# A change to a kernel

A Trainium2 kernel in raw Bass. Each change is traced through the code before it is run; then its result is given, and at the end why.

## The inputs

From the reference program:

~~~python
D_MODEL = 1024
BATCH = 1
SEQ = 512
DEPTH = 1
HEAD_DIM = 64
A_Q_HEADS = 6
A_KV_HEADS = 2
A_GROUPS = A_Q_HEADS // A_KV_HEADS
B_Q_HEADS = 6
B_KV_HEADS = 2
B_GROUPS = B_Q_HEADS // B_KV_HEADS
M_HEADS = 4
N_MEM = 256
GRID_W = 64
Q_BLOCK = 128
WINDOW = 128
ROPE_THETA = 10000.0
N_BRANCHES = 3
N_EXPERTS = 32
TOP_K = 4
D_EXPERT = D_MODEL
SWIGLU_ALPHA = 1.702
SWIGLU_LIMIT = 7.0
MOE_BLOCK = 128
EPS = 1e-6
A_Q = A_Q_HEADS * HEAD_DIM
A_KV = A_KV_HEADS * HEAD_DIM
B_Q = B_Q_HEADS * HEAD_DIM
B_KV = B_KV_HEADS * HEAD_DIM
M_Q = M_HEADS * HEAD_DIM
GATE_W = N_BRANCHES * D_MODEL
IN_WIDTH = A_Q + 2 * A_KV + B_Q + 2 * B_KV + M_Q + GATE_W
kernel_name = "hybrid_gated_gqa_window_memory_moe_encoder"
_drawn_inputs = setup_inputs
def setup_inputs(seed: int = 0) -> dict:
    key = jax.random.key(seed)
    ks = jax.random.split(key, 24)
    f32 = jnp.float32
    w = lambda k, shape, fan_in: jax.random.normal(k, shape, f32) * fan_in ** -0.5
    gain = lambda k, shape: 1.0 + 0.02 * jax.random.normal(k, shape, f32)
    small = lambda k, shape, sc: sc * jax.random.normal(k, shape, f32)
    L = DEPTH
    return {
        "x": jax.random.normal(ks[0], (BATCH, SEQ, D_MODEL), f32),
        "mem": jax.random.normal(ks[1], (BATCH, N_MEM, D_MODEL), f32),
        "norm_mix": gain(ks[2], (L, D_MODEL)),
        "w_in": w(ks[3], (L, D_MODEL, IN_WIDTH), D_MODEL),
        "q_norm_a": gain(ks[4], (L, HEAD_DIM)),
        "k_norm_a": gain(ks[5], (L, HEAD_DIM)),
        "sink_b": small(ks[6], (L, B_Q_HEADS), 0.5),
        "norm_mem": gain(ks[7], (L, D_MODEL)),
        "w_mem_kv": w(ks[8], (L, D_MODEL, 2 * M_Q), D_MODEL),
        "w_branch_a": w(ks[9], (L, A_Q, D_MODEL), A_Q),
        "w_branch_b": w(ks[10], (L, B_Q, D_MODEL), B_Q),
        "w_branch_m": w(ks[11], (L, M_Q, D_MODEL), M_Q),
        "w_out": w(ks[12], (L, D_MODEL, D_MODEL), D_MODEL),
        "norm_ffn": gain(ks[13], (L, D_MODEL)),
        "w_router": w(ks[14], (L, D_MODEL, N_EXPERTS), D_MODEL),
        "b_router": small(ks[15], (L, N_EXPERTS), 0.01),
        "w_gate_up": w(ks[16], (L, N_EXPERTS, D_MODEL, 2 * D_EXPERT), D_MODEL),
        "b_gate_up": small(ks[17], (L, N_EXPERTS, 2 * D_EXPERT), 0.02),
        "w_down": w(ks[18], (L, N_EXPERTS, D_EXPERT, D_MODEL), D_EXPERT),
        "b_down": small(ks[19], (L, N_EXPERTS, D_MODEL), 0.02),
        "norm_final": gain(ks[20], (D_MODEL,)),
    }
def setup_inputs(seed=0):
    import zlib
    import numpy as np
    out = dict(_drawn_inputs(seed))
    spreads = {}
    factors = {'norm_mix': 3.018,
     'q_norm_a': 6.422,
     'k_norm_a': 7.023,
     'sink_b': 61.576,
     'norm_mem': 5.471,
     'b_gate_up': 18.361,
     'b_down': 21.312,
     'norm_final': 8.678,
     'norm_ffn': 4.428,
     'b_router': 6.634}
    for name, (base, spread) in spreads.items():
        noise = np.random.default_rng([zlib.crc32(name.encode()), seed]).standard_normal(out[name].shape)
        drawn = base * np.exp(spread * noise) if base else spread * noise
        out[name] = __import__('jax').numpy.asarray(drawn.astype(out[name].dtype))
    for name, factor in factors.items():
        out[name] = (out[name] * factor).astype(out[name].dtype)
    return out
~~~

## The kernel

This version passes the check below. Parts that the changes do not touch are left out, as marked.

~~~python
from contextlib import ExitStack
import numpy as np
import concourse.bass as bass
from concourse import mybir
ALU = mybir.AluOpType
ACT = mybir.ActivationFunctionType
AX_X = mybir.AxisListType.X
F32 = mybir.dt.float32
F32R = mybir.dt.float32r
BF16 = mybir.dt.bfloat16
I32 = mybir.dt.int32
U32 = mybir.dt.uint32
P = 128
D = 1024
SEQ = 512
TB = SEQ // P
KD = D // P
N_MEM = 256
MB = N_MEM // P
HD = 64
N_Q = 6
GROUPS = 3
M_HEADS = 4
GRID_W = 64
EPS = 1e-6
SCALE = HD ** -0.5
MASKED = -1e30
N_EXP = 32
TOP_K = 4
ALPHA = 1.702
LIMIT = 7.0
SLOTS = 96
MAX_JOBS = (SEQ * TOP_K + N_EXP * (SLOTS - 1)) // SLOTS + 1
MOST_BLOCKS = -(-SEQ // SLOTS)
MIN_PAIRS = SEQ * TOP_K // SLOTS // 2
NJ = MAX_JOBS + MAX_JOBS % 2 + 1
QA, KA, VA = 0, 384, 512
QB, KB, VB = 640, 1024, 1152
QM, GATES = 1280, 1536
COLS = 512
UNIT = KD * COLS
W_ROPE = 4 * TB * HD
CONST_W = 3 * P + 8 + 2 * P
def constants():
    pos = np.arange(SEQ, dtype=np.int32)
    def cos_sin(p, d):
        inv = np.float32(10000.0) ** (-np.arange(0, d, 2, dtype=np.float32) / np.float32(d))
        ang = p.astype(np.float32)[:, None] * inv[None, :].astype(np.float32)
        c, s = np.cos(ang), np.sin(ang)
        return np.concatenate([c, c], 1), np.concatenate([-s, s], 1)
# ... lines 51 to 63 left out
    before = (p[:, None] < p[None, :]).astype(np.float32)
# ... lines 65 to 70 left out
    def __init__(self, eng, sem, start=0):
        self.eng, self.sem, self.n = eng, sem, start
    def inc(self, ins):
        ins.then_inc(self.sem, 1)
        self.n += 1
    def link(self, ins):
        self.inc(ins)
        self.eng.wait_ge(self.sem, self.n)
def encoder_kernel(nc, x, mem, norm_mix, w_in, q_norm_a, k_norm_a, sink_b, norm_mem, w_mem_kv,
# ... lines 80 to 82 left out
    with ctx:
        KIB = 1024
        base = -(-nc.sbuf_base // 32) * 32
        ctx.enter_context(nc.sbuf_tensor("whole_sbuf", [P, (nc.sbuf_usable_end - base - 64) // 4], F32))
        def sb(name, shape, dt, at):
            return nc.alloc_sbuf_tensor_at(name, shape, dt, offset=base + at)
        def sem(name):
            return ctx.enter_context(nc.semaphore(name))
# ... lines 91 to 126 left out
        def small(name, shape, dt):
            nonlocal at
            t = sb(name, shape, dt, at)
            size = int(np.prod(shape[1:])) * (2 if dt == BF16 else 4)
            at += -(-size // 32) * 32
            return t
# ... lines 133 to 160 left out
        before = small("before", [P, P], F32)
# ... lines 162 to 190 left out
        at_hi = sb("at_hi", [P, KD, SLOTS], F32R, 176 * KIB)
        at_lo = sb("at_lo", [P, KD, SLOTS], F32R, 180 * KIB)
        g_sb = sb("g_sb", [SLOTS, COLS], F32, 184 * KIB)
        sg_sb = sb("sg_sb", [SLOTS, COLS], F32, 186 * KIB)
        act_sb = sb("act_sb", [SLOTS, COLS], F32, 188 * KIB)
        y_sb = sb("y_sb", [SLOTS, D], F32, 190 * KIB)
        slot_hot = sb("slot_hot", [P, TB, SLOTS], F32, 194 * KIB)
        at = 196 * KIB
        place_job = small("place_job", [P, TB, NJ], F32)
        gate_job = small("gate_job", [P, TB, NJ], F32)
        job_hot_b = small("job_hot_b", [96, NJ], BF16)
        expert_b = small("expert_b", [96, 2, SLOTS], BF16)
        slot_rhs = small("slot_rhs", [P, TB, 4], F32)
        slot_miss = small("slot_miss", [SLOTS, 2], F32)
        slot_row = small("slot_row", [SLOTS, 2], I32)
        slot_gate = small("slot_gate", [SLOTS, 2], F32)
        job_table = small("job_table", [1, 2, 64], I32)
        table_end = small("table_end", [1, 1], F32)
        mark_sb = small("mark_sb", [1, 1], F32)
        assert at <= 200 * KIB
        xf = sb("xf", [P, TB, D], F32, 96 * KIB)
        final_gain = sb("final_gain", [P, D], F32, 112 * KIB)
        final_stat = sb("final_stat", [P, 4, TB], F32, 206 * KIB + 1824)
        f_ss, f_ms, f_rt, f_rstd = (final_stat[:, n, :] for n in range(4))
        ps = ctx.enter_context(nc.psum_tensor("ps", [P, 8, 512], F32))
        h2_rows = nc.dram_tensor("h2_rows", (SEQ + SLOTS, D), F32).ap()
        x_rows = nc.dram_tensor("x_rows", (SEQ + SLOTS, D), F32).ap()
        x_in = [sem(f"x_in{t}") for t in range(TB)]
        mem_in = sem("mem_in")
        const_in = sem("const_in")
        gains_in = sem("gains_in")
# ... lines 222 to 246 left out
        gemm_ps = sem("gemm_ps")
# ... lines 248 to 298 left out
        slot_ready = sem("slot_ready")
        moe_chain = sem("moe_chain")
        xg_in = [sem(f"xg_in{i}") for i in range(2)]
        xt_ps = sem("xt_ps")
        xt_hi_done = sem("xt_hi_done")
        xt_lo_done = sem("xt_lo_done")
        g_ready = sem("g_ready")
        sg_ready = sem("sg_ready")
        act_clamped = sem("act_clamped")
        act_ready = sem("act_ready")
        at_ps = sem("at_ps")
        at_hi_done = sem("at_hi_done")
        at_lo_done = sem("at_lo_done")
        y_ready = sem("y_ready")
        added = sem("added")
        marked = sem("marked")
        xf_in = [sem(f"xf_in{t}") for t in range(TB)]
        fgain_in = sem("fgain_in")
        fsq_done = sem("fsq_done")
        fms_ready = sem("fms_ready")
        frt_ready = sem("frt_ready")
        out_ready = sem("out_ready")
        out_done = sem("out_done")
        w_in_k = w_in[0].rearrange("(k p) n -> p k n", p=P)
        w_kv_k = w_mem_kv[0].rearrange("(k p) n -> p k n", p=P)
        w_out_k = w_out[0].rearrange("(k p) n -> p k n", p=P)
        def kview(t, k, n):
            return t[:, 0:k * n].rearrange("p (k n) -> p k n", k=k)
        def unit_parts(u):
            r = kview(raw[u % 2], KD, COLS)
            if u < 3:
                return [(r, w_in_k[:, :, u * COLS:(u + 1) * COLS])]
# ... lines 331 to 343 left out
        UNITS = 18
        BANK = [0 if u == 3 else 4 * (u % 2) for u in range(18)]
        UNIT_K = [KD] * 4 + [KD, 3, KD, 3, KD, 2] * 2 + [KD, KD]
        UNIT_TB = [TB, TB, TB, MB] + [TB] * 14
        GEMMS = [0]
# ... lines 349 to 354 left out
        def halves(u):
            mid = (UNIT_K[u] + 1) // 2
            return ((0, mid), (mid, UNIT_K[u]))
        def split_high(act, u):
            if u >= 2:
                act.wait_ge(gemm_ps, GEMMS[u - 1])
            for a, b in halves(u):
                act.wait_ge(*((first_in, 16) if u == a == 0 else (raw_in[u % 2], RAW_BASE[u])))
                nc.scalar.activation(wh[u % 2][:, a * COLS:b * COLS], raw[u % 2][:, a * COLS:b * COLS],
                                     ACT.Copy).then_inc(wh_done, 1)
        def split_low(dve, u, parts=(0, 1)):
            for n in parts:
                a, b = halves(u)[n]
                dve.wait_ge(wh_done, 2 * u + n + 1)
                nc.vector.tensor_tensor(wl[u % 2][:, a * COLS:b * COLS], raw[u % 2][:, a * COLS:b * COLS],
                                        wh[u % 2][:, a * COLS:b * COLS].bitcast(F32), ALU.subtract).then_inc(wl_done, 1)
        HEADS = [("a", GROUPS * g + j, g, j) for g in range(2) for j in range(GROUPS)]
        HEADS += [("m", m // 2 + GROUPS * (m % 2), m % 2, 6 + m // 2) for m in range(M_HEADS)]
        HEADS += [("b", GROUPS * g + j, g, GROUPS + j) for g in range(2) for j in range(GROUPS)]
        NH = len(HEADS)
        FIRST = {n: "amb".index(HEADS[n][0]) for n in range(NH) if n == 0 or HEADS[n][0] != HEADS[n - 1][0]}
        FIRST_B = M_HEADS + N_Q
        WIDTH = {"m": N_MEM, "a": SEQ, "b": 3 * P}
        PAIRS = (GROUPS, M_HEADS // 2, GROUPS)
        PREP_BANKS = [0, 4, 7, 11]
        PREP_LOW = [0, 4, 7, 11]
        PREP_HIGH = [0, 3, 5, 8]
        def window(qb):
            lo, hi = max(qb - 1, 0), min(qb + 2, TB)
            return lo, hi, lo - (qb - 1)
        wgu = w_gate_up[0].rearrange("e (k p) n -> e p k n", p=P)
        wdn = w_down[0].rearrange("e (k p) n -> e p k n", p=P)
        PARTS, HALF = 12, UNIT // 2
        RAW_SLOTS, SPLIT_SLOTS = 8, 6
        LEAD = 4
        def expert_part(e, p):
            c, f = p // 2, p % 2
            if c < 4:
                n = (c % 2) * D + (c // 2) * COLS
                return wgu[e, :, 4 * f:4 * f + 4, n:n + COLS]
            k = 4 * (c - 4) + 2 * f
            return wdn[e, :, k:k + 2, :]
        def half_of(ring, m, slots):
            m = m % slots
            return ring[m // 2][:, (m % 2) * HALF:(m % 2 + 1) * HALF]
        def raw_part(m):
            t = half_of(raw, m, RAW_SLOTS)
            return t.rearrange("p (k n) -> p k n", n=COLS if m % PARTS < 8 else D)
        POOL_PARTS = (1, 5, 9)
        DVE_PARTS = tuple(p for p in range(PARTS) if p not in POOL_PARTS)
        W1, G1 = 2 * UNITS, GEMMS[UNITS]
        def wait_low(eng, i, m):
            for parts, done, start in ((POOL_PARTS, wl_pool, LEAD - 2), (DVE_PARTS, wl_done, W1 - LEAD + 2)):
                if m % PARTS in parts:
                    eng.wait_ge(done, i * (2 * len(parts)) + (start + m // PARTS * len(parts) + parts.index(m % PARTS) + 1))
        def wait_raw(eng, i, m):
            eng.wait_ge(part_in[m % RAW_SLOTS], i * 48 + 16 * (m // RAW_SLOTS + 1))
        CHAIN, FIRST_CHAIN = 3, 1
        block = ctx.enter_context(nc.Block())
        @block.sync
        def _(sp):
# ... lines 416 to 418 left out
            def load_unit(u):
                if u >= 2:
                    sp.wait_ge(wl_done, 2 * (u - 1))
                for dst, src in unit_parts(u):
                    sp.dma_start(dst, src).then_inc(raw_in[u % 2], 16)
# ... lines 424 to 434 left out
            for u in range(2, UNITS):
                load_unit(u)
                if u == 5:
                    sp.wait_ge(gemm_ps, GEMMS[4])
                    sp.dma_start(rope_b[:].rearrange("p a t d -> p (a t d)"), rope[:, W_ROPE // 2:]).then_inc(rope_b_in, 16)
            sp.wait_ge(y_ps, NH)
            sp.dma_start(ffn_gain[:], norm_ffn.to_broadcast([P, D])).then_inc(router_in, 16)
            sp.wait_ge(gemm_ps, GEMMS[16])
            sp.dma_start(router_w[:], w_router[0].rearrange("(k p) e -> p k e", p=P)).then_inc(router_in, 16)
            sp.dma_start(router_b[:], b_router[0].rearrange("(e a) -> e a", a=1)).then_inc(router_in, 16)
# ... lines 445 to 459 left out
            for t in range(TB):
                sp.wait_ge(x2_done, TB + t + 1)
                sp.dma_start(x_rows[t * P:(t + 1) * P, :], x2[:, t, :]).then_inc(rows_out, 16)
                sp.wait_ge(h2_done, t + 1)
                sp.dma_start(h2_rows[t * P:(t + 1) * P, :], h2[:, t, :]).then_inc(rows_out, 16)
            def load_part(e, i, m):
                if m >= RAW_SLOTS:
                    wait_low(sp, i, m - RAW_SLOTS)
                sp.dma_start(raw_part(m), expert_part(e, m % PARTS)).then_inc(part_in[m % RAW_SLOTS], 16)
# ... lines 469 to 487 left out
            sp.dma_start(final_gain[:], norm_final.rearrange("(a n) -> a n", a=1).to_broadcast([P, D])).then_inc(fgain_in, 16)
            sp.wait_ge(added, pairs_but_one * 32 + 48)
            for t in range(TB):
                sp.dma_start(xf[:, t, :], x_rows[t * P:(t + 1) * P, :]).then_inc(xf_in[t], 16)
            for t in range(TB):
                sp.wait_ge(out_ready, t + 1)
# ... lines 494 to 496 left out
        def _(act):
# ... lines 498 to 516 left out
            def take_mem():
                for q in range(KD // 2):
                    act.wait_ge(tr_ps, KD + q + 1)
                    for k in (2 * q, 2 * q + 1):
                        ins = nc.scalar.activation(mem_hi[:, k, :], ps[:, 4 + q, (k % 2) * N_MEM:(k % 2 + 1) * N_MEM], ACT.Identity,
                                                   scale=gains[:, KD + k:KD + k + 1])
                    ins.then_inc(h_hi_done, 1)
            def take_proj(u, pieces, row=0):
                for t in range(UNIT_TB[u]):
                    if u == 0 and t == 2:
                        take_mem()
                    act.wait_ge(gemm_ps, GEMMS[u] + t + 1)
                    for dst, a, b in pieces(t):
                        src, n = ps[:, BANK[u] + t, a:b], b - a
                        if n == N_Q * HD:
                            dst = dst.rearrange("p (j g d) -> p g j d", g=2, d=HD)
                            src = src.rearrange("p (g j d) -> p g j d", g=2, d=HD)
                        ins = nc.scalar.activation(dst, src, ACT.Copy, scale=row_rstd[:, row + t:row + t + 1])
                    ins.then_inc(proj_done, 1)
# ... lines 536 to 543 left out
            def prepare(b):
                for j in range(PAIRS[b]):
                    act.wait_ge(qk_ps, PREP_BANKS[b] + j + 1)
                    nc.scalar.activation(q_t[0:HD, j, :], ps[0:HD, 4 + j, :], ACT.Copy).then_inc(qk_low, 1)
                act.wait_ge(qk_ps, PREP_BANKS[b + 1])
                nc.scalar.activation(k_t[:], ps[:, 4 + PAIRS[b], :], ACT.Copy).then_inc(qk_low, 1)
# ... lines 550 to 563 left out
            def take_probs_t(n):
                kind = HEADS[n][0]
                if n:
                    act.wait_ge(y_ps, n)
                for qb in range(TB):
                    act.wait_ge(pt_ps, TB * n + qb + 1)
                    lo, hi = window(qb)[:2] if kind == "b" else (0, WIDTH[kind] // P)
                    nc.scalar.activation(probs_t[:, lo:hi, qb * P:(qb + 1) * P],
                                         ps[:, 4 + qb % 2, 0:(hi - lo) * P].rearrange("p (c q) -> p c q", q=P),
                                         ACT.Copy).then_inc(pt_done, 1)
            def take_y(n):
                half, chunk = HEADS[n][2:]
                act.wait_ge(y_ps, n + 1)
                nc.scalar.activation(y_t[HD * half:HD * (half + 1), chunk, :], ps[HD * half:HD * (half + 1), 6 + n % 2, :],
                                     ACT.Copy).then_inc(y_done, 1)
            act.wait_ge(q_zero, 1)
            prepare(0)
            act.wait_ge(gemm_ps, GEMMS[4])
            take_proj(3, lambda t: [(kv_mem[:, t, :], 0, COLS)], row=TB)
            exps(0)
# ... lines 584 to 599 left out
            def take_merged(ks):
                for k in ks:
                    act.wait_ge(mt_ps, k + 1)
                    nc.scalar.activation(h_hi[:, k, :], ps[:, k, :], ACT.Copy).then_inc(m_hi_done, 1)
            for i in range(6):
                g = 4 + 2 * i
                for t in range(TB):
                    act.wait_ge(gemm_ps, GEMMS[g] + t + 1)
                    if i:
                        act.wait_ge(gated_done, TB * (i - 1) + t + 1)
# ... lines 610 to 615 left out
            def moe_high(i, m):
                wait_raw(act, i, m)
                if m >= SPLIT_SLOTS or not isinstance(i, int):
                    act.wait_ge(gemm_ps, i * (2 * PARTS) + (G1 + m - SPLIT_SLOTS + 1))
                nc.scalar.activation(half_of(wh, m, SPLIT_SLOTS), half_of(raw, m, RAW_SLOTS), ACT.Copy).then_inc(wh_done, 1)
            def square(t):
                act.wait_ge(x2_done, TB + t + 1)
                if t:
                    act.wait_ge(sq2_done, t)
                nc.scalar.activation(ps[:, 2:4, :], x2[:, t, :].rearrange("p (a n) -> p a n", a=2), ACT.Square,
                                     accum_out=row_ss[:, t:t + 1]).then_inc(sq2_done, 1)
                act.wait_ge(ms2_ready, t + 1)
                nc.scalar.activation(row_rt[:, t:t + 1], row_ms[:, t:t + 1], ACT.Sqrt).then_inc(rt2_ready, 1)
            def take_h2(t):
                act.wait_ge(h2t_ps, t + 1)
                if t:
                    act.wait_ge(lt_ps, t)
                nc.scalar.activation(h2_t[:, 0:4, :], ps[:, 0, :].rearrange("p (k m) -> p k m", k=4),
                                     ACT.Copy).then_inc(h2t_a, 1)
            act.wait_ge(gemm_ps, GEMMS[17])
            for m in range(2):
                moe_high(0, m)
            for t in range(TB):
                square(t)
                if t == TB - 1:
                    act.wait_ge(gemm_ps, GEMMS[UNITS])
                    moe_high(0, 2)
                if t:
# ... lines 644 to 651 left out
            def take_xt(n, h):
                act.wait_ge(xt_ps, n * 2 + h + 1)
                nc.scalar.activation(xt_hi[:, 4 * h:4 * h + 4, :], ps[:, 7 - h, 0:4 * SLOTS].rearrange("p (k m) -> p k m", k=4),
                                     ACT.Copy).then_inc(xt_hi_done, 1)
# ... lines 656 to 659 left out
            with act.Fori(0, n_pairs) as i:
                for b in range(2):
                    j = i * 2 + b
                    def take_act(h):
                        act.wait_ge(at_ps, j * 2 + h + 1)
                        nc.scalar.activation(at_hi[:, 4 * h:4 * h + 4, :], ps[:, 7 - h, 0:4 * SLOTS].rearrange("p (k m) -> p k m", k=4),
                                             ACT.Copy).then_inc(at_hi_done, 1)
                    for p in range(PARTS):
# ... lines 668 to 670 left out
                        if p == 2 or p == 6:
                            act.wait_ge(g_ready, j * 2 + p // 6 + 1)
                            nc.scalar.activation(sg_sb[:], g_sb[:], ACT.Sigmoid, scale=ALPHA).then_inc(sg_ready, 1)
                        if p >= 10:
                            take_xt(j + 1, p - 10)
                    act.wait_ge(gemm_ps, j * PARTS + (G1 + PARTS))
                    act.wait_ge(added, j * 16 + 16)
                    act.wait_ge(slot_ready, j + 1)
                    for n in range(2):
                        nc.scalar.activation(y_sb[:, n * COLS:(n + 1) * COLS], ps[0:SLOTS, 4 + n, :], ACT.Copy,
                                             scale=slot_gate[:, b:b + 1]).then_inc(y_ready, 1)
            for t in range(TB):
# ... lines 683 to 686 left out
                nc.scalar.activation(f_rt[:, t:t + 1], f_ms[:, t:t + 1], ACT.Sqrt).then_inc(frt_ready, 1)
        @block.gpsimd
        def _(pool):
            step = Tally(pool, pool_chain)
            pool.dma_start(band[:, 0:2, :], fixed[:, 3 * P + 8:5 * P + 8].rearrange("p (a n) -> p a n", a=2)).then_inc(band_in, 16)
            pool.dma_start(ident_b[:], fixed[:, 0:P]).then_inc(band_in, 16)
            nc.gpsimd.memset(ones[:], 1.0)
            nc.gpsimd.memset(band[:, 2, :], MASKED).then_inc(ones_ready, 1)
            for g in range(3):
                rows = slice(N_EXP * g, N_EXP * (g + 1))
                pool.dma_start(bias_f[rows, 0:2 * D], b_gate_up[0]).then_inc(bias_in, 16)
                pool.dma_start(bias_f[rows, 2 * D:3 * D], b_down[0]).then_inc(bias_in, 16)
            pool.wait_ge(bias_in, 96)
            def to_parts(rows):
                step.inc(nc.gpsimd.tensor_copy(bias_gu[rows, :], bias_f[rows, 0:2 * D]))
                step.link(nc.gpsimd.tensor_copy(bias_down[rows, :], bias_f[rows, 2 * D:3 * D]))
            def take_off(rows):
                step.inc(nc.gpsimd.tensor_tensor(bias_f[rows, 0:2 * D], bias_f[rows, 0:2 * D], bias_gu[rows, :], ALU.subtract))
                step.link(nc.gpsimd.tensor_tensor(bias_f[rows, 2 * D:3 * D], bias_f[rows, 2 * D:3 * D], bias_down[rows, :],
                                                  ALU.subtract))
            to_parts(slice(0, 96))
            for lo in (32, 64):
                take_off(slice(lo, lo + 32))
                to_parts(slice(lo, lo + 32))
            take_off(slice(64, 96))
            to_parts(slice(64, 96))
            nc.gpsimd.memset(q_t[:], 0.0).then_inc(q_zero, 1)
            def gather(n, s):
                nc.gpsimd.indirect_dma_start(out=xg[s][:], out_offset=None, in_=h2_rows,
                                             in_offset=bass.IndirectOffsetOnAxis(ap=slot_row[:, s:s + 1], axis=0)).then_inc(xg_in[s], 16)
            def mark(marks):
                pool.wait_ge(marked, marks + 1)
                nc.gpsimd.tensor_tensor(mark_sb[:], ones[0:1, 0:1], ones[0:1, 0:1], ALU.mult).then_inc(marked, 1)
            pool.dma_start(x_rows[SEQ:SEQ + SLOTS, :], x[0, 0:SLOTS, :]).then_inc(added, 16)
            def pool_low(i, m):
                pool.wait_ge(wh_done, i * (2 * PARTS) + (W1 + m + 1))
                nc.gpsimd.tensor_tensor(half_of(wl, m, SPLIT_SLOTS), half_of(raw, m, RAW_SLOTS),
                                        half_of(wh, m, SPLIT_SLOTS).bitcast(F32), ALU.subtract).then_inc(wl_pool, 1)
            for m in range(1, LEAD):
                pool_low(0, m)
            pool.wait_ge(rows_out, 16 * (1 + 2 * TB))
            nc.gpsimd.memset(mark_sb[:], 0.0).then_inc(marked, 1)
            pool.wait_ge(slot_ready, 1)
            gather(0, 0)
            n_pairs = pool.value_load(job_table[0:1, 1, 0:1], min_val=MIN_PAIRS, max_val=NJ // 2)
            with pool.Fori(0, n_pairs) as i:
                for b in range(2):
                    j = i * 2 + b
                    for p in range(PARTS):
                        if p == 5:
                            pool.wait_ge(slot_ready, j + 2)
                            mark(j * 2)
                            gather(j + 1, 1 - b)
                        if (p + LEAD) % PARTS in POOL_PARTS:
                            pool_low(i, b * PARTS + p + LEAD)
                    pool.wait_ge(y_ready, j * 2 + 2)
                    pool.wait_ge(added, j * 16 + 16)
                    mark(j * 2 + 1)
                    nc.gpsimd.indirect_dma_start(out=x_rows, out_offset=bass.IndirectOffsetOnAxis(ap=slot_row[:, b:b + 1], axis=0),
                                                 in_=y_sb[:], in_offset=None, compute_op=ALU.add).then_inc(added, 16)
            pool.wait_ge(added, n_pairs * 32 + 16)
            for s in range(2):
                pool.wait_ge(xg_in[s], n_pairs * 16 + 16 * (1 - s))
        @block.vector
        def _(dve):
            step = Tally(dve, dve_chain)
            dve.wait_ge(tr_ps_gain, 1)
            nc.vector.tensor_copy(gains[:], ps[:, 0, 0:2 * KD]).then_inc(gains_ready, 1)
            dve.wait_ge(gains_ready, 1)
            for k in range(KD):
                dve.wait_ge(h_hi_done, k + 1)
                nc.vector.scalar_tensor_tensor(out=h_lo[:, k, :], in0=ps[:, k, :], scalar=gains[:, k:k + 1],
                                               in1=h_hi[:, k, :].bitcast(F32), op0=ALU.mult, op1=ALU.subtract).then_inc(h_lo_done, 1)
            split_low(dve, 0)
            split_low(dve, 1)
            dve.wait_ge(sq_done, TB + MB)
            nc.vector.tensor_scalar(row_ms[:, 0:6], row_ss[:, 0:6], 1.0 / D, EPS, ALU.mult, ALU.add).then_inc(ms_ready, 1)
            dve.wait_ge(rt_ready, 1)
            nc.vector.reciprocal(row_rstd[:, 0:6], row_rt[:, 0:6]).then_inc(rstd_ready, 1)
# ... lines 766 to 775 left out
            step.link(nc.vector.tensor_tensor(squares[:], proj[:, :, 0:COLS], proj[:, :, 0:COLS], ALU.mult))
            step.link(nc.vector.tensor_reduce(head_ss[:], squares[:].rearrange("p t (h d) -> p (t h) d", d=HD), AX_X, ALU.add))
            nc.vector.tensor_scalar(head_ss[:], head_ss[:], 1.0 / HD, EPS, ALU.mult, ALU.add).then_inc(ms_ready, 1)
            dve.wait_ge(rt_ready, 2)
            step.link(nc.vector.reciprocal(head_ss[:], head_rt[:]))
# ... lines 781 to 810 left out
            def prepare(b):
                for j in range(PAIRS[b]):
                    dve.wait_ge(qk_ps, PREP_BANKS[b] + j + 1)
                    nc.vector.tensor_copy(q_t[HD:P, GROUPS + j, :], ps[HD:P, 4 + j, :]).then_inc(qk_high, 1)
            def maxima(n, half):
                kind, h = HEADS[n][:2]
                qs = slice(2 * half, 2 * half + 2)
                dve.wait_ge(score_ps, TB * n + 2 * half + 2)
                m = head_max[:, n % 2, qs]
                step.link(nc.vector.tensor_reduce(m, ps[:, qs, 0:WIDTH[kind]], AX_X, ALU.max))
                if kind == "b":
                    step.link(nc.vector.tensor_tensor(m, m, sinks8[:, h, qs], ALU.max))
                nc.vector.tensor_scalar(neg_max[:, n % 2, qs], m, -SCALE, None, ALU.mult).then_inc(max_ready, 1)
            def normalise(n, half):
                kind = HEADS[n][0]
                qs = slice(2 * half, 2 * half + 2)
                total = row_sum[:, n % 2, qs]
                dve.wait_ge(exp_done, TB * n + 2 * half + 2)
                if kind == "b":
                    dve.wait_ge(sink_done, 2 * (n - FIRST_B) + half + 1)
                    step.link(nc.vector.tensor_tensor(total, total, sink_exp[:, n % 2, qs], ALU.add))
                step.link(nc.vector.reciprocal(row_inv[:, n % 2, qs], total))
                for qb in range(2 * half, 2 * half + 2):
                    p = probs[:, qb, 0:WIDTH[kind]]
                    nc.vector.tensor_scalar(p, p, row_inv[:, n % 2, qb:qb + 1], None, ALU.mult).then_inc(probs_ready, 1)
# ... lines 836 to 855 left out
            def take_merged(ks):
                for k in ks:
                    dve.wait_ge(m_hi_done, k + 1)
                    nc.vector.tensor_tensor(h_lo[:, k, :], ps[:, k, :], h_hi[:, k, :].bitcast(F32), ALU.subtract).then_inc(m_lo_done, 1)
            for i in range(6):
# ... lines 861 to 866 left out
                for t in range(TB):
                    dve.wait_ge(gemm_ps, GEMMS[5 + 2 * i] + t + 1)
                    dve.wait_ge(gate_done, TB * i + t + 1)
                    m = merged[:, t, half * COLS:(half + 1) * COLS]
# ... lines 871 to 877 left out
                    dve.wait_ge(gated_done, TB * i + t + 1)
                    nc.vector.tensor_tensor(m, m, gated[:, t % 2, :], ALU.add).then_inc(merge_done, 1)
                if i == 5:
                    split_low(dve, 16, (1,))
                    take_merged(range(KD // 2, KD))
                split_low(dve, 7 + 2 * i)
            def moe_low(i, m):
                dve.wait_ge(wh_done, i * (2 * PARTS) + (W1 + m + 1))
                nc.vector.tensor_tensor(half_of(wl, m, SPLIT_SLOTS), half_of(raw, m, RAW_SLOTS),
                                        half_of(wh, m, SPLIT_SLOTS).bitcast(F32), ALU.subtract).then_inc(wl_done, 1)
            def add_x(n, t):
                dve.wait_ge(gemm_ps, GEMMS[16 + n] + t + 1)
                v = x2[:, t, n * COLS:(n + 1) * COLS]
                nc.vector.tensor_tensor(v, v, ps[:, 4 * n + t, :], ALU.add).then_inc(x2_done, 1)
            def norm_h2(t):
                dve.wait_ge(sq2_done, t + 1)
                nc.vector.tensor_scalar(row_ms[:, t:t + 1], row_ss[:, t:t + 1], 1.0 / D, EPS, ALU.mult, ALU.add).then_inc(ms2_ready, 1)
                dve.wait_ge(rt2_ready, t + 1)
                step.link(nc.vector.reciprocal(row_rstd[:, t:t + 1], row_rt[:, t:t + 1]))
                nc.vector.scalar_tensor_tensor(out=h2[:, t, :], in0=x2[:, t, :], scalar=row_rstd[:, t:t + 1], in1=ffn_gain[:],
                                               op0=ALU.mult, op1=ALU.mult).then_inc(h2_done, 1)
            def take_h2(t):
                dve.wait_ge(h2t_ps, t + 1)
                if t:
                    dve.wait_ge(lt_ps, t)
                nc.vector.tensor_copy(h2_t[:, 4:8, :], ps[:, 1, :].rearrange("p (k m) -> p k m", k=4)).then_inc(h2t_d, 1)
            def add_router_bias(t):
                dve.wait_ge(lt_ps, t + 1)
                nc.vector.tensor_scalar(logits_t[:, t, :], ps[0:N_EXP, 4 + t, 0:P], router_b[:, 0:1], None, ALU.add).then_inc(lt_sb, 1)
            def take_top(t):
                dve.wait_ge(lg_ps, t + 1)
                step.link(nc.vector.tensor_copy(logits[:, t, :], ps[:, 4 + t, P:P + N_EXP]))
                step.link(nc.vector.max(top_v[:, t, :], logits[:, t, :]))
                step.inc(nc.vector.max_index(top_i[:, t, :], top_v[:, t, :], logits[:, t, :]))
                nc.vector.tensor_scalar(top_neg[:, t:t + 1], top_v[:, t, 0:1], -1.0, None, ALU.mult).then_inc(top_ready, 1)
            experts = counter[:, 0:N_EXP].rearrange("p (e k) -> p e k", k=1).to_broadcast([P, N_EXP, TOP_K])
            def choose(t):
                dve.wait_ge(dve_chain, step.n)
                step.link(nc.vector.tensor_copy(top_if[:, t, :], top_i[:, t, :]))
                step.link(nc.vector.tensor_tensor(one_hot[:, t, :, :], experts,
                                                  top_if[:, t:t + 1, 0:TOP_K].to_broadcast([P, N_EXP, TOP_K]), ALU.is_equal))
                step.link(nc.vector.tensor_reduce(chosen[:, t, :], one_hot[:, t, :, :], AX_X, ALU.add))
                ins = nc.vector.tensor_tensor(chosen_sum[:, t + 1, :], chosen_sum[:, t, :], chosen[:, t, :], ALU.add)
                if t == TB - 1:
                    ins.then_inc(chosen_ready, 1)
                else:
                    step.inc(ins)
# ... lines 925 to 927 left out
            def first_slots():
                dve.wait_ge(dve_chain, step.n)
                for t in range(TB):
                    nc.vector.tensor_scalar(slot_hot[:, t, :], counter[:, 0:SLOTS], place[:, t, 0:1], None, ALU.is_equal)
                nc.vector.tensor_copy(slot_rhs[:, :, 2:3], route_gate[:, :, 0:1]).then_inc(slot_hot_ready, 1)
            def take_slots(n, s, chain):
                dve.wait_ge(slot_ps, n + 1)
                nc.vector.tensor_scalar(slot_miss[:, s:s + 1], ps[0:SLOTS, 7, 1:2], cols[0:SLOTS, 5:6], cols[0:SLOTS, 4:5],
                                        ALU.mult, ALU.add).then_inc(moe_chain, 1)
                nc.vector.tensor_copy(slot_gate[:, s:s + 1], ps[0:SLOTS, 7, 2:3])
                dve.wait_ge(moe_chain, chain)
                nc.vector.tensor_tensor(slot_row[:, s:s + 1], slot_miss[:, s:s + 1], ps[0:SLOTS, 7, 0:1], ALU.add).then_inc(slot_ready, 1)
            dve.wait_ge(x2_in, 16 * TB)
            for t in range(TB):
# ... lines 942 to 980 left out
            step.link(nc.vector.scalar_tensor_tensor(out=place[:], in0=place[:], scalar=1.0, in1=chosen[:], op0=ALU.add, op1=ALU.mult))
            nc.vector.tensor_scalar(place[:], place[:], -1.0, None, ALU.add).then_inc(place_ready, 1)
            dve.wait_ge(place_ready, 1)
            for t in range(TB):
# ... lines 985 to 1006 left out
            step.inc(nc.vector.scalar_tensor_tensor(out=place_job[:], in0=counter[:, 0:NJ].rearrange("p (a j) -> p a j", a=1).to_broadcast([P, TB, NJ]),
                                                    scalar=-float(SLOTS), in1=ps[:, 5, 0:TB * 64].rearrange("p (t j) -> p t j", t=TB)[:, :, 0:NJ],
                                                    op0=ALU.mult, op1=ALU.add))
            step.link(nc.vector.tensor_copy(gate_job[:], ps[:, 6, 0:TB * 64].rearrange("p (t j) -> p t j", t=TB)[:, :, 0:NJ]))
            dve.wait_ge(dve_chain, step.n)
            nc.vector.memset(table_end[:], 0.0).then_inc(table_ready, 1)
            def make_slots(n, s):
                for t in range(TB):
                    nc.vector.tensor_scalar(slot_hot[:, t, :], counter[:, 0:SLOTS], place_job[:, t, bass.ds(n, 1)], None, ALU.is_equal)
                nc.vector.tensor_copy(expert_b[:, s, :], job_hot_b[:, bass.ds(n, 1)].to_broadcast([96, SLOTS]))
                nc.vector.tensor_copy(slot_rhs[:, :, 2:3], gate_job[:, :, bass.ds(n, 1)]).then_inc(slot_hot_ready, 1)
            def low_t(dst, hi, h, done, ready, value):
                dve.wait_ge(ready, value)
                nc.vector.tensor_tensor(dst[:, 4 * h:4 * h + 4, :], ps[:, 7 - h, 0:4 * SLOTS].rearrange("p (k m) -> p k m", k=4),
                                        hi[:, 4 * h:4 * h + 4, :].bitcast(F32), ALU.subtract).then_inc(done, 1)
# ... lines 1022 to 1025 left out
            with dve.Fori(0, n_pairs) as i:
                for b in range(2):
                    j = i * 2 + b
                    for p in range(PARTS):
                        h = p // 6
                        if p == 2 or p == 6:
                            dve.wait_ge(gemm_ps, j * PARTS + (G1 + p))
                            nc.vector.tensor_scalar(g_sb[:], ps[0:SLOTS, 2 * h, :], LIMIT, None, ALU.min).then_inc(g_ready, 1)
                        if p == 4 or p == 8:
                            h = p // 8
                            dve.wait_ge(gemm_ps, j * PARTS + (G1 + p))
                            nc.vector.tensor_scalar(act_sb[:], ps[0:SLOTS, 2 * h + 1, :], LIMIT, -LIMIT, ALU.min, ALU.max).then_inc(act_clamped, 1)
                            dve.wait_ge(act_clamped, j * 2 + h + 1)
                            nc.vector.scalar_tensor_tensor(out=act_sb[:], in0=act_sb[:], scalar=1.0, in1=sg_sb[:],
                                                           op0=ALU.add, op1=ALU.mult).then_inc(act_ready, 1)
                        if p == 6 or p == 10:
                            h = p // 10
                            low_t(at_lo, at_hi, h, at_lo_done, at_hi_done, j * 2 + h + 1)
                        if p == 1:
                            dve.wait_ge(gemm_ps, j * PARTS + G1)
                            dve.wait_ge(slot_ps, j + 1)
                            make_slots(j + 1, 1 - b)
                        if p == 5:
                            dve.wait_ge(added, j * 16 + 16)
                            take_slots(j + 1, 1 - b, j * CHAIN + (FIRST_CHAIN + 2))
                        if (p + LEAD) % PARTS in DVE_PARTS:
                            moe_low(i, b * PARTS + p + LEAD)
                        if p == 3 or p == 7:
                            h = p // 7
                            dve.wait_ge(sg_ready, j * 2 + h + 1)
                            nc.vector.tensor_tensor(sg_sb[:], g_sb[:], sg_sb[:], ALU.mult).then_inc(moe_chain, 1)
                            if h == 0:
                                dve.wait_ge(moe_chain, j * CHAIN + (FIRST_CHAIN + 1))
                            else:
                                dve.wait_ge(moe_chain, j * CHAIN + (FIRST_CHAIN + 3))
                        if p >= 10:
                            low_t(xt_lo, xt_hi, p - 10, xt_lo_done, xt_hi_done, j * 2 + (3 + p - 10))
            dve.wait_ge(fgain_in, 16)
            for t in range(TB):
                dve.wait_ge(fsq_done, t + 1)
                nc.vector.tensor_scalar(f_ms[:, t:t + 1], f_ss[:, t:t + 1], 1.0 / D, EPS, ALU.mult, ALU.add).then_inc(fms_ready, 1)
                dve.wait_ge(frt_ready, t + 1)
                step.link(nc.vector.reciprocal(f_rstd[:, t:t + 1], f_rt[:, t:t + 1]))
                nc.vector.scalar_tensor_tensor(out=xf[:, t, :], in0=xf[:, t, :], scalar=f_rstd[:, t:t + 1], in1=final_gain[:],
                                               op0=ALU.mult, op1=ALU.mult).then_inc(out_ready, 1)
        @block.tensor
        def _(pe):
            def three(bank, hi, lo, w_hi, w_lo, start, stop):
                nc.tensor.matmul(bank, hi, w_hi, start=start, stop=False)
                nc.tensor.matmul(bank, hi, w_lo, start=False, stop=False)
                return nc.tensor.matmul(bank, lo, w_hi, start=False, stop=stop)
            def gemm(u, hi, lo, free, ks=None, ready=None):
# ... lines 1078 to 1081 left out
                for t in range(UNIT_TB[u]):
# ... lines 1083 to 1090 left out
                    if ks[-1] == n_k - 1:
                        last.then_inc(gemm_ps, 1)
            def turn(bank, col, src):
                n = src.shape[0]
                return nc.tensor.transpose(ps[0:src.shape[1], bank, col:col + n], src, ident[0:n, 0:n])
# ... lines 1096 to 1157 left out
            def turn_probs(n, qb):
                kind = HEADS[n][0]
                pe.wait_ge(probs_ready, TB * n + qb + 1)
                if qb >= 2 or n:
                    pe.wait_ge(pt_done, TB * n + qb - 1)
                lo, hi, off = window(qb) if kind == "b" else (0, WIDTH[kind] // P, 0)
                for c in range(hi - lo):
                    last = turn(4 + qb % 2, c * P, probs[:, qb, (off + c) * P:(off + c + 1) * P])
                last.then_inc(pt_ps, 1)
# ... lines 1167 to 1196 left out
            def turn_merged(ks, free):
                if ks[0]:
                    pe.wait_ge(merge_done, 4 * TB)
                for k in ks:
                    free(k)
                    for t in range(TB):
                        last = turn(k, t * P, merged[:, t, k * P:(k + 1) * P])
                    last.then_inc(mt_ps, 1)
            for i in range(6):
                def gate_bank(t):
                    if i == 0:
                        pe.wait_ge(exp_done, TB * NH)
                    else:
                        pe.wait_ge(gate_done, TB * (i - 1) + t + 1)
                def branch_bank(t):
                    if i == 0:
                        pe.wait_ge(y_lo_done, 1)
                    else:
                        pe.wait_ge(gated_done, TB * (i - 1) + t + 1)
# ... lines 1216 to 1225 left out
            def turn_h2(t):
                pe.wait_ge(h2_done, t + 1)
                if t:
                    pe.wait_ge(h2t_a, t)
                    pe.wait_ge(h2t_d, t)
                for k in range(KD):
                    last = turn(k // 4, (k % 4) * P, h2[:, t, k * P:(k + 1) * P])
                last.then_inc(h2t_ps, 1)
            def route(t):
                pe.wait_ge(router_in, 64)
                pe.wait_ge(h2t_a, t + 1)
                pe.wait_ge(h2t_d, t + 1)
                for k in range(KD):
                    last = nc.tensor.matmul(ps[0:N_EXP, 4 + t, 0:P], router_w[:, k, :], h2_t[:, k, :], start=k == 0, stop=k == KD - 1)
                last.then_inc(lt_ps, 1)
            def turn_logits(t):
                pe.wait_ge(lt_sb, t + 1)
                turn(4 + t, P, logits_t[:, t, :]).then_inc(lg_ps, 1)
            def router_between(t):
                if t == 2:
                    turn_h2(0)
                if t == 3:
                    route(0)
                    turn_h2(1)
# ... lines 1250 to 1256 left out
            def slots(n):
                pe.wait_ge(slot_hot_ready, n + 1)
                for t in range(TB):
                    last = nc.tensor.matmul(ps[0:SLOTS, 7, 0:4], slot_hot[:, t, :], slot_rhs[:, t, :], start=t == 0, stop=t == TB - 1)
                last.then_inc(slot_ps, 1)
# ... lines 1262 to 1283 left out
            def turn_tokens(s, h):
                for k in range(4):
                    last = turn(7 - h, k * SLOTS, xg[s][:, (4 * h + k) * P:(4 * h + k + 1) * P])
                last.then_inc(xt_ps, 1)
            def bias(bank, s, table, n):
                nc.tensor.matmul(bank, expert_b[:, s, :], table[:, n:n + COLS], start=True, stop=False)
# ... lines 1290 to 1296 left out
            with pe.Fori(0, n_pairs) as i:
                for b in range(2):
                    j = i * 2 + b
                    def turn_act(h):
                        pe.wait_ge(act_ready, j * 2 + h + 1)
                        for k in range(4):
                            last = turn(7 - h, k * SLOTS, act_sb[:, k * P:(k + 1) * P])
                        last.then_inc(at_ps, 1)
                    for p in range(PARTS):
                        c, f = p // 2, p % 2
                        h_w, l_w = half_of(wh, p + b * PARTS, SPLIT_SLOTS), half_of(wl, p + b * PARTS, SPLIT_SLOTS)
                        if c < 4:
# ... lines 1309 to 1313 left out
                            for k in range(4):
                                kk, w = 4 * f + k, slice(k * COLS, (k + 1) * COLS)
                                last = three(ps[0:SLOTS, c, :], xt_hi[:, kk, :], xt_lo[:, kk, :], h_w[:, w], l_w[:, w], False, kk == KD - 1)
                            last.then_inc(gemm_ps, 1)
                        else:
                            if p == 8:
                                pe.wait_ge(at_lo_done, j * 2 + 1)
                                for n in range(2):
                                    bias(ps[0:SLOTS, 4 + n, :], b, bias_down, n * COLS)
                            if p == 10:
                                pe.wait_ge(at_lo_done, j * 2 + 2)
                            wait_low(pe, i, b * PARTS + p)
                            for k in range(2):
                                kk = 4 * (c - 4) + 2 * f + k
                                for n in range(2):
                                    w = slice(k * D + n * COLS, k * D + (n + 1) * COLS)
                                    last = three(ps[0:SLOTS, 4 + n, :], at_hi[:, kk, :], at_lo[:, kk, :], h_w[:, w], l_w[:, w], False, kk == KD - 1)
                                if p == 9 and k == 0:
                                    turn_act(1)
                            last.then_inc(gemm_ps, 1)
                        if p == 2:
                            slots(j + 1)
                        if p == 5:
                            pe.wait_ge(slot_ready, j + 2)
                            turn_act(0)
                        if p == 9:
                            pe.wait_ge(xg_in[1 - b], i * 16 + (16 if b == 0 else 32))
                            turn_tokens(1 - b, 0)
                        if p == 10:
                            turn_tokens(1 - b, 1)
_INS = ["x", "mem", "norm_mix", "w_in", "q_norm_a", "k_norm_a", "sink_b", "norm_mem", "w_mem_kv", "w_branch_a", "w_branch_b",
        "w_branch_m", "w_out", "norm_ffn", "w_router", "b_router", "w_gate_up", "b_gate_up", "w_down", "b_down", "norm_final"]
def kernel(**inputs):
    import concourse.bacc as bacc
    from concourse.bass_utils import run_bass_kernel_spmd
    nc = bacc.Bacc("TRN2", target_bir_lowering=False, num_devices=1)
    fixed, rope = constants()
    arrays, args = {}, []
    for name, a in [(n, inputs[n]) for n in _INS] + [("fixed", fixed), ("rope", rope)]:
        a = np.ascontiguousarray(a)
        arrays[f"in_{name}"] = a
        args.append(nc.dram_tensor(f"in_{name}", a.shape, mybir.dt.from_np(a.dtype), kind="ExternalInput").ap())
    out = nc.dram_tensor("out_x", (1, SEQ, D), F32, kind="ExternalOutput").ap()
# ... lines 1357 to 1360 left out
~~~

## The check

Each version is built for the chip and then run in the instruction-level simulator with its race detector on. The run must end, and the outputs must be finite and agree with the reference within bounds. A version can fail by a data race, a semaphore race, a deadlock, NaN or inf, wrong values, a read of memory that it has not written, or a refusal by the build. The simulator fills memory that was never written with NaN and refuses most reads of bytes that still belong to an earlier tile. The race detector takes semaphore waits and drains, with what follows from them, as order. Queue order serves between TensorE's matmuls and transposes, except in the row-tile case below; on another engine it does not order a compute instruction's write after an earlier compute instruction's read, whatever the distance. It also counts as data races, when nothing orders them, two engines on one PSUM bank and 32-partition quadrant, reads included; two matmuls from different row tiles of one tiling mode into one bank and quadrant; and two Pool instructions in which different Q7 cores both read or both write the same 16 partitions, the cores being counted from each operand's start partition. A wait on an engine's compute instruction covers its earlier compute instructions. Most reads of SBUF or PSUM bytes last written under another tensor's name are refused, padding included.

## Change 1, to the kernel above

~~~diff
--- before.py
+++ after.py
@@ -203,6 +203,8 @@
         slot_rhs = small("slot_rhs", [P, TB, 4], F32)
         slot_miss = small("slot_miss", [SLOTS, 2], F32)
         slot_row = small("slot_row", [SLOTS, 2], I32)
+        no_row = small("no_row", [SLOTS, 1], I32)
+        sum_row = small("sum_row", [SLOTS, 2], I32)
         slot_gate = small("slot_gate", [SLOTS, 2], F32)
         job_table = small("job_table", [1, 2, 64], I32)
         table_end = small("table_end", [1, 1], F32)
@@ -312,6 +314,7 @@
         y_ready = sem("y_ready")
         added = sem("added")
         marked = sem("marked")
+        rows_kept = sem("rows_kept")
         xf_in = [sem(f"xf_in{t}") for t in range(TB)]
         fgain_in = sem("fgain_in")
         fsq_done = sem("fsq_done")
@@ -715,7 +718,7 @@
                 nc.gpsimd.indirect_dma_start(out=xg[s][:], out_offset=None, in_=h2_rows,
                                              in_offset=bass.IndirectOffsetOnAxis(ap=slot_row[:, s:s + 1], axis=0)).then_inc(xg_in[s], 16)
             def mark(marks):
-                pool.wait_ge(marked, marks + 1)
+                pool.wait_ge(marked, marks + 2)
                 nc.gpsimd.tensor_tensor(mark_sb[:], ones[0:1, 0:1], ones[0:1, 0:1], ALU.mult).then_inc(marked, 1)
             pool.dma_start(x_rows[SEQ:SEQ + SLOTS, :], x[0, 0:SLOTS, :]).then_inc(added, 16)
             def pool_low(i, m):
@@ -726,14 +729,19 @@
                 pool_low(0, m)
             pool.wait_ge(rows_out, 16 * (1 + 2 * TB))
             nc.gpsimd.memset(mark_sb[:], 0.0).then_inc(marked, 1)
+            nc.gpsimd.memset(no_row[:], 0).then_inc(marked, 1)
+            nc.gpsimd.memset(sum_row[:], 0).then_inc(rows_kept, 1)
             pool.wait_ge(slot_ready, 1)
             gather(0, 0)
             n_pairs = pool.value_load(job_table[0:1, 1, 0:1], min_val=MIN_PAIRS, max_val=NJ // 2)
+            pool.wait_ge(marked, 2)
             with pool.Fori(0, n_pairs) as i:
                 for b in range(2):
                     j = i * 2 + b
+                    pool.wait_ge(rows_kept, j + 1)
+                    nc.gpsimd.tensor_tensor(sum_row[:, b:b + 1], slot_row[:, b:b + 1], no_row[:], ALU.add).then_inc(rows_kept, 1)
                     for p in range(PARTS):
-                        if p == 5:
+                        if p == 3:
                             pool.wait_ge(slot_ready, j + 2)
                             mark(j * 2)
                             gather(j + 1, 1 - b)
@@ -741,8 +749,9 @@
                             pool_low(i, b * PARTS + p + LEAD)
                     pool.wait_ge(y_ready, j * 2 + 2)
                     pool.wait_ge(added, j * 16 + 16)
+                    pool.wait_ge(rows_kept, j + 2)
                     mark(j * 2 + 1)
-                    nc.gpsimd.indirect_dma_start(out=x_rows, out_offset=bass.IndirectOffsetOnAxis(ap=slot_row[:, b:b + 1], axis=0),
+                    nc.gpsimd.indirect_dma_start(out=x_rows, out_offset=bass.IndirectOffsetOnAxis(ap=sum_row[:, b:b + 1], axis=0),
                                                  in_=y_sb[:], in_offset=None, compute_op=ALU.add).then_inc(added, 16)
             pool.wait_ge(added, n_pairs * 32 + 16)
             for s in range(2):
@@ -1038,16 +1047,17 @@
                             dve.wait_ge(act_clamped, j * 2 + h + 1)
                             nc.vector.scalar_tensor_tensor(out=act_sb[:], in0=act_sb[:], scalar=1.0, in1=sg_sb[:],
                                                            op0=ALU.add, op1=ALU.mult).then_inc(act_ready, 1)
+                        if p == 3:
+                            dve.wait_ge(sg_ready, j * 2 + 1)
+                            dve.wait_ge(rows_kept, j + 1)
+                            take_slots(j + 1, 1 - b, j * CHAIN + (FIRST_CHAIN + 1))
                         if p == 6 or p == 10:
                             h = p // 10
                             low_t(at_lo, at_hi, h, at_lo_done, at_hi_done, j * 2 + h + 1)
-                        if p == 1:
-                            dve.wait_ge(gemm_ps, j * PARTS + G1)
+                        if p == 0:
+                            dve.wait_ge(gemm_ps, j * PARTS + (G1 - PARTS + 9))
                             dve.wait_ge(slot_ps, j + 1)
                             make_slots(j + 1, 1 - b)
-                        if p == 5:
-                            dve.wait_ge(added, j * 16 + 16)
-                            take_slots(j + 1, 1 - b, j * CHAIN + (FIRST_CHAIN + 2))
                         if (p + LEAD) % PARTS in DVE_PARTS:
                             moe_low(i, b * PARTS + p + LEAD)
                         if p == 3 or p == 7:
@@ -1055,7 +1065,7 @@
                             dve.wait_ge(sg_ready, j * 2 + h + 1)
                             nc.vector.tensor_tensor(sg_sb[:], g_sb[:], sg_sb[:], ALU.mult).then_inc(moe_chain, 1)
                             if h == 0:
-                                dve.wait_ge(moe_chain, j * CHAIN + (FIRST_CHAIN + 1))
+                                dve.wait_ge(moe_chain, j * CHAIN + (FIRST_CHAIN + 2))
                             else:
                                 dve.wait_ge(moe_chain, j * CHAIN + (FIRST_CHAIN + 3))
                         if p >= 10:
@@ -1331,7 +1341,7 @@
                                 if p == 9 and k == 0:
                                     turn_act(1)
                             last.then_inc(gemm_ps, 1)
-                        if p == 2:
+                        if p == 1:
                             slots(j + 1)
                         if p == 5:
                             pe.wait_ge(slot_ready, j + 2)
~~~

### Trace

1. Hunks in order.
 - Two small buffers, `no_row` [96,1] I32 and `sum_row` [96,2] I32, move later `small` tensors up by 64 bytes.
 - A new semaphore `rows_kept` appears.
 - `mark` waits for `marks + 2` instead of `marks + 1`.
 - Pool gains two memsets, a wait on `marked`, and a copy `sum_row[:, b] = slot_row[:, b] + no_row` per job. The gather moves from p 5 to p 3.
 - The scatter takes offsets from `sum_row`, after a wait on `rows_kept`.
 - On Vector, `take_slots` moves from p 5 to p 3 with different waits, `make_slots` moves from p 1 to p 0 with a lower `gemm_ps` value, and the chain numbers change.
 - On Tensor, `slots(j + 1)` (bank 7) moves from after p 2 to after p 1.

2. Space. The area starts at 196 KiB and must end by 200 KiB. MAX_JOBS = (2048 + 32*95)//96 + 1 = 54, so NJ = 55. place_job and gate_job take 896 each, job_hot_b 128, expert_b 384, slot_rhs 64. slot_miss, slot_row, no_row, sum_row and slot_gate take 32 each, 160 in all. job_table takes 512, table_end and mark_sb 64. The total is 3104 bytes of 4096, and `assert at <= 200 * KIB` holds.

3. First writers of the new names. `no_row` and `sum_row` are memset whole on Pool before the loop. Both memsets follow `pool.wait_ge(rows_out, 16 * (1 + 2 * TB))`, which is after every h2 row is stored. What earlier tensors overlay these bytes is in lines left out.

4. `marked`. The memsets of `mark_sb` and `no_row` bring it to 2. In job 0, `mark(0)` waits 2 and makes 3; `mark(1)` waits 3 and makes 4. In job 7, `mark(14)` waits 16, which is 2 plus fourteen marks. Each wait therefore needs every earlier increment, all from Pool. The loop's first read of `no_row` follows `pool.wait_ge(marked, 2)`.

5. `rows_kept`. The `sum_row` memset makes 1. The copy of job j waits j+1 and makes j+2: job 0 waits 1 and makes 2, job 7 waits 8 and makes 9, job 53 waits 54 and makes 55. The scatter waits j+2, so its own job's offsets have landed. Vector waits j+1 in job j, which is the copy of job j-1, or the memset for job 0. Pool alone increments, and each copy waits for the one before, so no different increments can meet a wait.

6. Is the Pool copy legal and exact? Both inputs and the output are int32 in SBUF. The Trainium skill's GPSIMD page says a tensor-tensor add with all operands one 32-bit integer dtype is exact, outside the fp32 path. Every operand starts at partition 0, so the Q7 cores keep the same partitions from one instruction to the next.

7. Does the copy read the right row list? It reads `slot_row[:, b]`, written by `take_slots(j, b)` in job j-1. In job j-1 Pool waited for `slot_ready` at (j-1)+2 = j+1, exactly that write. For job 0, `pool.wait_ge(slot_ready, 1)` precedes the loop. The next overwrite of that column is by Vector in job j+1, behind `rows_kept` j+2, which is this copy.

8. Can the copy overwrite offsets that a scatter still reads? `sum_row[:, b]` was last used by the scatter of job j-2, which takes `added` from 16 + 16(j-2) to 16j. At the end of job j-1 Pool waited for `added` at (j-1)*16 + 16 = 16j. That scatter is complete before the copy of job j.

9. The removed `dve.wait_ge(added, j * 16 + 16)` protected three things before `take_slots(j+1, 1-b)`.
 - Scatter offsets: the scatter now reads `sum_row`, so the question falls to the copy, closed in step 7.
 - The gather's read of `slot_row[:, 1-b]` was issued in job j-2. Tensor waited for its `xg_in` at p 9 of that job, then `xt_ps`, `xt_hi_done` and Vector's `low_t` follow. For column 0 in job 1 the reader is `gather(0, 0)`, whose tokens are turned before the loop in lines left out.
 - `slot_gate[:, 1-b]`, read by the Scalar engine as `scale=slot_gate[:, b:b + 1]` at the end of job j-1. The replacement is `dve.wait_ge(sg_ready, j * 2 + 1)`. That Sigmoid is in job j at p 2, issued on the same engine after both y_sb activations; a wait on it covers earlier instructions. The count fits: two increments per job, so 2j+1 is the first Sigmoid of job j.

10. Chain numbers. `moe_chain` begins at 1. In job 0 the slot_miss write makes 2 and `take_slots` waits 0*3 + 2 = 2. The p 3 multiply then makes 3 and waits 3; the p 7 multiply makes 4 and waits 4. In job 7 the values are 23, 24, 25, and the waits are 21+2, 21+3, 21+4. The source order puts `take_slots` before the multiply inside p 3, so the numbers match. The read of slot_miss after its write is thereby ordered.

11. `make_slots(j+1, 1-b)` at p 0. It overwrites slot_hot and slot_rhs, last read by `slots(j)`; `slot_ps` j+1 is that group's increment. It also overwrites `expert_b[:, 1-b]`, read as a bias operand in job j-1. The last such use is at p 8, `bias(ps[0:SLOTS, 4 + n, :], b, bias_down, ...)`, ahead of part 8's own matmuls. After part 8 of job j-1, `gemm_ps` stands at G1 + 12(j-1) + 9, the new wait value. In job 0 it is G1-3, met already, and column 1 has no reader in the loop yet. The largest index j+1 is 54, inside NJ = 55.

12. Did anything else lean on the old full-job `gemm_ps` wait at p 1? The g_sb path waits for G1 + 2 itself. `moe_low` writes a wl half whose reader was part m-6, and it waits for `wh_done`; `moe_high` waits for that part's `gemm_ps` first. Neither needs the removed value.

13. Bank 7. `slots(j+1)` now writes it after part 1. The earlier occupant is the token transpose of half 0, read by `take_xt` and then `low_t` with `xt_lo_done`. Part 0 multiplies with xt_lo chunks 0 to 3; the wait for them is in lines 1309-1313, left out, but Tensor must have that half before part 0. Vector reads bank 7 at p 3 after `slot_ps` j+2. The next Tensor write is `turn_act(0)` at p 5, behind `pe.wait_ge(slot_ready, j + 2)`, the last bank 7 read of `take_slots`. No other engine uses the bank in between.

14. Deadlock. Job 0: Vector p 0 makes slot_hot_ready 2, Tensor finishes part 1 and runs `slots(1)`, Vector p 2 needs parts 0 and 1, the Scalar Sigmoid needs g_ready. Vector p 3 then has slot_ps 2, sg_ready 1, rows_kept 1 and makes slot_ready 2. Pool at p 3 proceeds, having done `pool_low` for part 5 at p 1. Part 7's `moe_low` now follows the sg_ready wait, but nothing up to that Sigmoid needs part 7. A middle job adds only the copy of job j-1, which Pool issued long before. No cycle appears.

15. Gather at p 3 overwrites `xg[1-b]`, holding job j-1's tokens. Tensor turned them in job j-2 at p 9 and 10, and `slot_ready` j+2 comes after Vector waited on job j's `gemm_ps`, later on Tensor's queue. The order holds.

16. Weighing. No fault was found; the left-out lines carry only old waits. The riskiest new access is Vector's write of `slot_gate[:, 1-b]` without the scatter wait, closed by `dve.wait_ge(sg_ready, j * 2 + 1)`; next is the slot_row overwrite, closed by `dve.wait_ge(rows_kept, j + 1)`. The forecast is a pass.

Verdict before the run: it passes the check (chance of passing: 90 in 100).

### Result

The version passed the check.

## Why change 1 passed

A near version was refused by the build:

~~~text
AssertionError: tensor_tensor on nc.gpsimd: max on dt.int32 tiles is rejected by neuron-cc (NCC_EBIR039 "Integer operation max with dtype int32 not supported on Pool engine"): the neuron-cc build used here keeps 32-bit integer compares, max and min on the Vector engine by policy (the compiler back end's canOpExecuteOnPool), not for want of a Pool datapath; use nc.vector.tensor_tensor, and revisit this check if neuron-cc changes that policy
  line 1361, in kernel: encoder_kernel(nc, *args, out)
  line 690, in encoder_kernel: @block.gpsimd
  line 747, in _: nc.gpsimd.tensor_tensor(sum_row[:, b:b + 1], slot_row[:, b:b + 1], slot_row[:, b:b + 1], ALU.max).then_inc(rows_kept, 1)
~~~

From that version to this one (the hunks that bear on the fault; 4 others are left out):

~~~diff
--- before.py
+++ after.py
@@ -204,4 +204,5 @@
         slot_miss = small("slot_miss", [SLOTS, 2], F32)
         slot_row = small("slot_row", [SLOTS, 2], I32)
+        no_row = small("no_row", [SLOTS, 1], I32)
         sum_row = small("sum_row", [SLOTS, 2], I32)
         slot_gate = small("slot_gate", [SLOTS, 2], F32)
@@ -729,15 +730,19 @@
             pool.wait_ge(rows_out, 16 * (1 + 2 * TB))
             nc.gpsimd.memset(mark_sb[:], 0.0).then_inc(marked, 1)
+            nc.gpsimd.memset(no_row[:], 0).then_inc(marked, 1)
             nc.gpsimd.memset(sum_row[:], 0).then_inc(rows_kept, 1)
             pool.wait_ge(slot_ready, 1)
             gather(0, 0)
             n_pairs = pool.value_load(job_table[0:1, 1, 0:1], min_val=MIN_PAIRS, max_val=NJ // 2)
+            pool.wait_ge(marked, 2)
             with pool.Fori(0, n_pairs) as i:
                 for b in range(2):
                     j = i * 2 + b
+                    pool.wait_ge(rows_kept, j + 1)
+                    nc.gpsimd.tensor_tensor(sum_row[:, b:b + 1], slot_row[:, b:b + 1], no_row[:], ALU.add).then_inc(rows_kept, 1)
                     for p in range(PARTS):
-                        if p == 5:
+                        if p == 3:
                             pool.wait_ge(slot_ready, j + 2)
-                            mark(j)
+                            mark(j * 2)
                             gather(j + 1, 1 - b)
                         if (p + LEAD) % PARTS in POOL_PARTS:
@@ -745,6 +750,6 @@
                     pool.wait_ge(y_ready, j * 2 + 2)
                     pool.wait_ge(added, j * 16 + 16)
-                    nc.gpsimd.tensor_tensor(sum_row[:, b:b + 1], slot_row[:, b:b + 1], slot_row[:, b:b + 1], ALU.max).then_inc(rows_kept, 1)
                     pool.wait_ge(rows_kept, j + 2)
+                    mark(j * 2 + 1)
                     nc.gpsimd.indirect_dma_start(out=x_rows, out_offset=bass.IndirectOffsetOnAxis(ap=sum_row[:, b:b + 1], axis=0),
                                                  in_=y_sb[:], in_offset=None, compute_op=ALU.add).then_inc(added, 16)
~~~

The added Pool instruction is where the build could most easily have refused. Here the offsets for the scatter are copied as int32 on Pool. The passing line does it by addition: `nc.gpsimd.tensor_tensor(sum_row[:, b:b + 1], slot_row[:, b:b + 1], no_row[:], ALU.add)`. Both inputs and the output are int32, the form the GPSIMD page calls an exact integer add. `no_row` holds zero from `nc.gpsimd.memset(no_row[:], 0)`, and `pool.wait_ge(marked, 2)` precedes the first read.

The near version copied with `slot_row` against itself under `ALU.max`. Its message gives the rule: 32-bit integer max is rejected on Pool by policy, not for want of a datapath. The near version's order and counts were not run, because the build stopped first.

The earlier `take_slots` also needs its hazards closed. `slot_row` column 1-b is rewritten behind `dve.wait_ge(rows_kept, j + 1)`, which is the copy of job j-1. `slot_gate` column 1-b is rewritten behind `dve.wait_ge(sg_ready, j * 2 + 1)`, a Sigmoid issued after both `y_sb` activations of that job. The scatter reads `sum_row` and waits `rows_kept` j+2.

On a chip. No chip run of this version is shown, and a pass in the simulator leaves that open.

The trace in hindsight. Step 6 decided the build question: an int32 add on Pool is allowed, and the message shows that max is not. Steps 7, 8 and 9 decided the order. The space sum is 3104 of 4096 bytes, `moe_chain` runs 2, 3, 4 in job 0, and the `gemm_ps` wait equals G1 + 12(j-1) + 9. Step 13 rested on left-out lines for the `xt_lo_done` wait before part 0, and step 9 on those turning the tokens of `gather(0, 0)`. Step 3 left open what overlays the new bytes. The pass settles these for the simulator only.

To carry over. When a Pool copy of an int32 tensor is added so that its source can be rewritten sooner, check that the ALU operation is accepted for int32 on Pool, and that each removed wait's other readers, such as a per-row scale, have a new wait or are ordered by waits that remain.
